# A change to a kernel

A Trainium2 kernel in Tile for eight cores. Each change is traced through the code before it is run; then its result is given, and at the end why.

## The inputs

From the reference program:

~~~python
D_MODEL = 1024
BATCH = 1
SEQ = 512
DEPTH = 1
D_MIX = D_MODEL
D_HGRN = D_MIX // 2
N_HGRN_HEADS = 4
HGRN_HEAD_DIM = D_HGRN // N_HGRN_HEADS
D_CONV = D_MIX - D_HGRN
N_CONV_GROUPS = 8
CONV_WIDTH = 31
D_FF = 2816
CHUNK = 64
ALPHA = (2.0 * DEPTH) ** 0.25
BETA = (8.0 * DEPTH) ** -0.25
LN_EPS = 1e-5
RMS_EPS = 1e-6
D_IN = 4 * D_HGRN + 2 * D_CONV
kernel_name = 'hgrn2_conformer_conv_hybrid_deepnorm'
_first_inputs = setup_float32
_narrow_inputs = setup_float32
~~~

The reference program's inputs, by name, type and shape, before any split over the cores:

~~~text
x: bfloat16 [1, 512, 1024]
ffn1_w_gate: bfloat16 [1, 1024, 2816]
ffn1_w_up: bfloat16 [1, 1024, 2816]
ffn1_w_down: bfloat16 [1, 2816, 1024]
ln1_g: bfloat16 [1, 1024]
ln1_b: bfloat16 [1, 1024]
w_in: bfloat16 [1, 1024, 3072]
lb_logits: bfloat16 [2, 512]
hgrn_norm_g: bfloat16 [1, 512]
conv_w: bfloat16 [1, 31, 1, 512]
conv_b: bfloat16 [1, 512]
conv_ln_g: bfloat16 [1, 512]
conv_ln_b: bfloat16 [1, 512]
w_out: bfloat16 [1, 1024, 1024]
ln2_g: bfloat16 [1, 1024]
ln2_b: bfloat16 [1, 1024]
ffn2_w_gate: bfloat16 [1, 1024, 2816]
ffn2_w_up: bfloat16 [1, 1024, 2816]
ffn2_w_down: bfloat16 [1, 2816, 1024]
ln3_g: bfloat16 [1, 1024]
ln3_b: bfloat16 [1, 1024]
~~~

## The kernel

This version passes the check below.

~~~python
from concourse import mybir, bass
F32 = mybir.dt.float32
I32 = mybir.dt.int32
BF = mybir.dt.bfloat16
U8 = mybir.dt.uint8
ACT = mybir.ActivationFunctionType
OP = mybir.AluOpType
ENG = mybir.EngineType
CORES = ("core_a", "core_b", "hbm")
GROUPS = [list(range(8))]
ALPHA = 2.0 ** 0.25
LN_EPS = 1e-5
RMS_EPS = 1e-6
NH = 2
TN = 512 // NH
TO = TN // 8
CH = 32
NC_ = TN // CH
FT = [(0, 128), (128, 128), (256, 96)]
def input_shard_spec():
    col = (None, None, CORES)
    row = (None, CORES, None)
    return {
        "ffn1_w_gate": col, "ffn1_w_up": col, "ffn1_w_down": row,
        "ffn2_w_gate": col, "ffn2_w_up": col, "ffn2_w_down": row,
    }
def kernel(tc, ins, outs):
    nc = tc.nc
    out = outs[0]
    pid = nc.partition_id()
    head = pid // 2
    from contextlib import ExitStack
    with ExitStack() as es:
        const = es.enter_context(tc.sbuf_pool(name="const", bufs=1))
        wts = es.enter_context(tc.sbuf_pool(name="wts", bufs=1))
        work = es.enter_context(tc.sbuf_pool(name="work", bufs=1))
        tmp = es.enter_context(tc.sbuf_pool(name="tmp", bufs=2))
        ps = es.enter_context(tc.psum_pool(name="ps", bufs=1))
        es.enter_context(tc.manual_schedule(engines={ENG.PE}))
        def psum(shape, dt, tag, bufs):
            return ps.tile(shape, dt, tag=tag, bufs=bufs, name=tag)
        def after(d, x):
            tc.add_manual_dep(d.ins, x.ins.name, mybir.DependencyInfo(mybir.DependencyClass.Sync, mybir.DependencyReason.DATA), reason="pace")
        xs = work.tile([128, 4, 1024], BF, name="xs")
        x_in = ins["x"][0].rearrange("(j p) d -> p j d", p=128)
        wg, wu, wd = [], [], []
        for f in (1, 2):
            wg.append(wts.tile([128, 8, 352], BF, name=f"wg{f}"))
            wu.append(wts.tile([128, 8, 352], BF, name=f"wu{f}"))
            wd.append(wts.tile([128, 3, 1024], BF, name=f"wd{f}"))
        win = wts.tile([128, 8, 512], BF, name="win")
        wo = wts.tile([128, 8, 1024], BF, name="wo")
        prm = const.tile([128, 128], BF, name="prm")
        gate = [ins[f"ffn{f}_w_gate"][0].rearrange("(a p) f -> p a f", p=128) for f in (1, 2)]
        up = [ins[f"ffn{f}_w_up"][0].rearrange("(a p) f -> p a f", p=128) for f in (1, 2)]
        w_in = ins["w_in"][0].rearrange("(a p) f -> p a f", p=128)
        w_out = ins["w_out"][0]
        warm = const.tile([128, 512], BF, name="warm")
        nc.vector.memset(warm[:], 0.0)
        dummy = const.tile([128, 1], F32, name="dummy")
        nc.scalar.activation(dummy[:], warm[:, 0:1], ACT.Silu)
        nc.sync.dma_start(out=xs[:, 0, :], in_=x_in[:, 0, :])
        nc.scalar.dma_start(out=xs[:, 1, :], in_=x_in[:, 1, :])
        for a in range(0, 8, 2):
            nc.sync.dma_start(out=wg[0][:, a:a + 2, :], in_=gate[0][:, a:a + 2, :])
        for a in range(0, 8, 2):
            nc.scalar.dma_start(out=wu[0][:, a:a + 2, :], in_=up[0][:, a:a + 2, :])
        for j in range(2, 4):
            nc.sync.dma_start(out=xs[:, j, :], in_=x_in[:, j, :])
        def load_down(i):
            f = i + 1
            d = ins[f"ffn{f}_w_down"][0]
            return [nc.sync.dma_start(out=wd[i][:, 0, :], in_=d[0:128, :]),
                    nc.sync.dma_start(out=wd[i][:, 1, :], in_=d[128:256, :]),
                    nc.sync.dma_start(out=wd[i][0:96, 2, :], in_=d[256:352, :])]
        load_down(0)
        for a in range(0, 8, 4):
            nc.sync.dma_start(out=win[:, a:a + 4, 0:128], in_=w_in[:, a:a + 4, bass.ds(head * 128 + 512, 128)])
        for k, base in ((2, 2048), (3, 2560), (0, 1536), (1, 1024)):
            nc.sync.dma_start(out=win[:, :, 256 + 64 * k:320 + 64 * k], in_=w_in[:, :, bass.ds(pid * 64 + base, 64)])
        for a in range(0, 8, 4):
            nc.sync.dma_start(out=win[:, a:a + 4, 128:256], in_=w_in[:, a:a + 4, bass.ds(head * 128, 128)])
        ident = const.tile([128, 128], BF, name="ident")
        nc.gpsimd.memset(ident[:], 0.0)
        nc.gpsimd.affine_select(out=ident[:], in_=ident[:], pattern=[[-1, 128]], compare_op=OP.not_equal, fill=1.0, base=0, channel_multiplier=1)
        nc.gpsimd.memset(prm[:], 0.0)
        r = 0
        row = {}
        def prow(n, rows, cols, src):
            nonlocal r
            row[n] = r
            nc.gpsimd.dma_start(out=prm[r:r + rows, cols], in_=src)
            r += rows
        full, lo, hi = slice(0, 128), slice(0, 64), slice(64, 128)
        for n in ("ln1_g", "ln1_b"):
            prow(n, 8, full, ins[n][0].rearrange("(m p) -> m p", p=128))
        prow("lb", 2, full, ins["lb_logits"][:, bass.ds(head * 128, 128)])
        prow("gam", 1, lo, ins["hgrn_norm_g"][0:1, bass.ds(pid * 64, 64)])
        prow("cb", 1, hi, ins["conv_b"][0:1, bass.ds(pid * 64, 64)])
        cw = ins["conv_w"][0, :, 0, bass.ds(pid * 64, 64)]
        prow("cw", 31, lo, cw)
        nc.gpsimd.dma_start(out=prm[row["cw"] + 1:row["cw"] + 32, hi], in_=cw)
        r += 1
        for n in ("conv_ln_g", "conv_ln_b"):
            prow(n, 8, hi, ins[n][0].rearrange("(m p) -> m p", p=64))
        for n in ("ln2_g", "ln2_b", "ln3_g", "ln3_b"):
            prow(n, 8, full, ins[n][0].rearrange("(m p) -> m p", p=128))
        hid = const.tile([128, 128], BF, name="hid")
        nc.vector.tensor_scalar(hid[:], ident[:], 0.5, None, OP.mult)
        id2 = const.tile([128, 64], BF, name="id2")
        nc.vector.tensor_copy(id2[0:64], ident[0:64, 0:64])
        nc.vector.tensor_copy(id2[64:128], ident[64:128, 64:128])
        ones_d = const.tile([128, 128], BF, name="ones_d")
        nc.gpsimd.memset(ones_d[:], 1.0 / 1024)
        ones_r = const.tile([128, 64], BF, name="ones_r")
        nc.gpsimd.memset(ones_r[0:64, :], 1.0 / 128)
        nc.gpsimd.memset(ones_r[64:128, :], 1.0 / 512)
        maskf = const.tile([128, 4, CH], F32, name="maskf")
        nc.gpsimd.memset(maskf[:], 1.0)
        nc.gpsimd.affine_select(out=maskf[:], in_=maskf[:], pattern=[[CH, 4], [1, CH]], compare_op=OP.is_ge, fill=0.0, base=0, channel_multiplier=-1)
        nc.gpsimd.affine_select(out=maskf[:], in_=maskf[:], pattern=[[-CH, 4], [0, CH]], compare_op=OP.is_ge, fill=0.0, base=0, channel_multiplier=1)
        mask = const.tile([128, 128], U8, name="mask")
        nc.gpsimd.tensor_copy(mask[:], maskf[:].rearrange("p a b -> p (a b)"))
        blk = const.tile([128, 4], BF, name="blk")
        nc.gpsimd.memset(blk[:], 1.0)
        nc.gpsimd.affine_select(out=blk[:], in_=blk[:], pattern=[[-CH, 4]], compare_op=OP.is_ge, fill=0.0, base=0, channel_multiplier=1)
        nc.gpsimd.affine_select(out=blk[:], in_=blk[:], pattern=[[CH, 4]], compare_op=OP.is_ge, fill=0.0, base=CH - 1, channel_multiplier=-1)
        scT = [const.tile([128, 128], BF, name=f"scT{j}") for j in range(4)]
        for t in scT:
            nc.gpsimd.memset(t[:], 0.0)
        ubuf = work.tile([128, 32 + 512], BF, name="ubuf")
        nc.gpsimd.memset(ubuf[:, 0:34], 0.0)
        d1 = [work.tile([128, TN], F32, name=f"d1{h}") for h in range(NH)]
        for t in d1:
            nc.gpsimd.memset(t[:], 0.0)
        la = work.tile([128, 17], F32, name="la")
        nc.gpsimd.memset(la[:, 0:1], 1.0)
        xT = work.tile([128, 8, 512], BF, name="xT")
        pv = const.tile([128, 128], F32, name="pv")
        ex = {}
        cdg = const.tile([128, 16, 64], BF, name="cdg")
        lbt = const.tile([128, 4], F32, name="lbt")
        hgam = const.tile([128, 1], F32, name="hgam")
        sc = {}
        def params():
            pp = psum([128, 128], BF, "misc", 2)
            nc.tensor.transpose(pp[:], prm[:], ident[:])
            nc.vector.tensor_copy(pv[:], pp[:])
            for n in ("ln1_g", "ln1_b", "ln2_g", "ln2_b", "ln3_g", "ln3_b"):
                ex[n] = const.tile([128, 8, TO], BF, name="ex_" + n)
                nc.gpsimd.tensor_copy(ex[n][:], pv[:, row[n]:row[n] + 8].unsqueeze(2).to_broadcast([128, 8, TO]))
            for n in ("conv_ln_g", "conv_ln_b"):
                ex[n] = const.tile([128, 8, TO], BF, name="ex_" + n)
                nc.gpsimd.tensor_copy(ex[n][64:128], pv[64:128, row[n]:row[n] + 8].unsqueeze(2).to_broadcast([64, 8, TO]))
            nc.vector.tensor_tensor(lbt[:, 0:1], pv[:, row["lb"]:row["lb"] + 1], pv[:, row["lb"] + 1:row["lb"] + 2], OP.subtract)
            nc.scalar.activation(lbt[:, 1:2], lbt[:, 0:1], ACT.Tanh, scale=0.5)
            nc.vector.tensor_scalar(lbt[:, 2:3], lbt[:, 1:2], -0.25, 0.25, OP.mult, OP.add)
            nc.vector.tensor_scalar(lbt[:, 3:4], lbt[:, 1:2], 0.25, 0.75, OP.mult, OP.add)
            nc.vector.tensor_scalar(lbt[:, 0:1], lbt[:, 1:2], 0.25, -0.25, OP.mult, OP.add)
            sc["fs"], sc["fb"], sc["nfs"] = lbt[:, 2:3], lbt[:, 3:4], lbt[:, 0:1]
            nc.vector.tensor_scalar(hgam[:], pv[:, row["gam"]:row["gam"] + 1], 0.5, None, OP.mult)
            sc["cb"] = pv[64:128, row["cb"]:row["cb"] + 1]
            cwh = const.tile([128, 16], F32, name="cwh")
            nc.vector.tensor_scalar(cwh[:], pv[:, row["cw"]:row["cw"] + 32:2], 0.5, None, OP.mult)
            nc.vector.tensor_tensor(cdg[:], id2[:].unsqueeze(1).to_broadcast([128, 16, 64]), cwh[:].unsqueeze(2).to_broadcast([128, 16, 64]), OP.mult)
        def a2a(name, src, shape, stream):
            dst = work.tile(shape, BF, name=name)
            with tc.collective(replica_groups=GROUPS, shared_outs=[dst[:]], sems=1, stream=stream) as cc:
                inc = cc.remote_dma_broadcast_einops(dst[:], src[:], remote_sem=cc.sems[0], rearrange="R p S f -> S p R f")
                cc.wait_inc(cc.sems[0], inc, acquire=[dst[:]])
            return dst
        def gather(name, src, shape, stream):
            dst = work.tile(shape, BF, name=name)
            with tc.collective(replica_groups=GROUPS, shared_outs=[dst[:]], sems=1, stream=stream) as cc:
                inc = cc.remote_dma_broadcast_einops(dst[:], src[:], remote_sem=cc.sems[0], repeat="R p f -> S p R f")
                cc.wait_inc(cc.sems[0], inc, acquire=[dst[:]])
            return dst
        def rsqrt(name, v):
            shape = list(v.shape)
            y = tmp.tile(shape, F32, name="rsy")
            a = tmp.tile(shape, F32, name="rsa")
            nc.vector.tensor_scalar(y[:].bitcast(I32), v[:].bitcast(I32), -0.5, float(0x5f375a86), OP.mult, OP.add)
            for _ in range(2):
                nc.vector.tensor_tensor(a[:], y[:], y[:], OP.mult)
                nc.vector.scalar_tensor_tensor(a[:], a[:], -0.5, v[:], OP.mult, OP.mult)
                nc.vector.scalar_tensor_tensor(y[:], a[:], 1.5, y[:], OP.add, OP.mult)
            return y
        def ffn_partial(i, h, rhs, streaming, res):
            hT = work.tile([128, 3, TN], BF, name=f"hT{i}{h}")
            def act(ft, g, u):
                cn = FT[ft][1]
                sl = tmp.tile([128, TN], BF, name="sl")
                nc.scalar.activation(sl[0:cn], g, ACT.Silu)
                res["mul"] = nc.vector.tensor_tensor(hT[0:cn, ft, :], sl[0:cn], u, OP.mult)
            if streaming:
                accs = []
                for w, tags in ((wg[i], ("gu", "gu", "y")), (wu[i], ("y", "misc", "misc"))):
                    acc = [psum([128, TN], F32, t, 2) for t in tags]
                    for m in range(8):
                        for ft, (c0, cn) in enumerate(FT):
                            nc.tensor.matmul(acc[ft][0:cn], lhsT=w[:, m, c0:c0 + cn], rhs=rhs(m), start=(m == 0), stop=(m == 7))
                    accs.append(acc)
                for ft, (c0, cn) in enumerate(FT):
                    act(ft, accs[0][ft][0:cn], accs[1][ft][0:cn])
                yield
            else:
                for ft, (c0, cn) in enumerate(FT):
                    pg = psum([128, 2, TN], F32, "gu", 2)
                    for w, dst in ((wg[i], 0), (wu[i], 1)):
                        for m in range(8):
                            nc.tensor.matmul(pg[0:cn, dst, :], lhsT=w[:, m, c0:c0 + cn], rhs=rhs(m), start=(m == 0), stop=(m == 7))
                    act(ft, pg[0:cn, 0, :], pg[0:cn, 1, :])
                    yield
            Y = work.tile([128, 8, 8, TO], BF, name=f"Y{i}{h}")
            Yv = Y[:].rearrange("p s m t -> p m s t")
            for m in range(0, 8, 2):
                py = psum([128, 2, 8, TO], F32, "y", 2)
                for mm in range(2):
                    for ft, (c0, cn) in enumerate(FT):
                        nc.tensor.matmul(py[:, mm], lhsT=wd[i][0:cn, ft, (m + mm) * 128:(m + mm + 1) * 128], rhs=hT[0:cn, ft, :], start=(ft == 0), stop=(ft == 2))
                nc.vector.tensor_copy(Yv[:, m], py[:, 0])
                nc.scalar.copy(Yv[:, m + 1], py[:, 1])
                if m < 6:
                    yield
            res["Y"] = Y
        def layer_norm(name, r_, add_psum, g, b, res):
            zz = work.tile([128, 8, 2, TO], BF, name="zz" + name)
            nc.vector.scalar_tensor_tensor(zz[:, :, 0, :], r_, ALPHA, add_psum, OP.mult, OP.add)
            nc.vector.tensor_tensor(zz[:, :, 1, :], zz[:, :, 0, :], zz[:, :, 0, :], OP.mult)
            yield
            st = psum([128, 2, TO], F32, "misc", 2)
            for m in range(8):
                nc.tensor.matmul(st[:], lhsT=ones_d[:], rhs=zz[:, m], start=(m == 0), stop=(m == 7))
            mu = work.tile([128, TO], F32, name="mu" + name)
            nc.scalar.copy(mu[:], st[:, 0])
            m2 = work.tile([128, TO], F32, name="m2" + name)
            nc.scalar.activation(m2[:], st[:, 0], ACT.Square)
            xn = work.tile([128, 8, TO], BF, name="xn" + name)
            nc.gpsimd.tensor_tensor(xn[:], zz[:, :, 0, :], mu[:].unsqueeze(1).to_broadcast([128, 8, TO]), OP.subtract)
            nc.gpsimd.tensor_tensor(xn[:], xn[:], g[:], OP.mult)
            var = work.tile([128, TO], F32, name="va" + name)
            nc.vector.tensor_tensor(var[:], st[:, 1], m2[:], OP.subtract)
            nc.vector.tensor_scalar(var[:], var[:], 0.0, LN_EPS, OP.max, OP.add)
            rs = rsqrt(name, var)
            xo = work.tile([128, 8, TO], BF, name="xo" + name)
            nc.vector.tensor_tensor(xo[:], xn[:], rs[:].unsqueeze(1).to_broadcast([128, 8, TO]), OP.mult)
            nc.vector.tensor_tensor(xo[:], xo[:], b[:], OP.add)
            res["xn"] = xo
        def reduce_ln(name, rx, r_, g, b, res):
            pz = psum([128, 8, TO], F32, "misc", 2)
            for R in range(8):
                nc.tensor.matmul(pz[:], lhsT=hid[:], rhs=rx[:, R, :], start=(R == 0), stop=(R == 7))
            yield from layer_norm(name, r_, pz[:], g, b, res)
        def views(X):
            v = X[:].rearrange("p r (m t) -> p m r t", m=8)
            return lambda m: v[:, m]
        state = {"T": None}
        pace = {}
        def half(h):
            st = f"s{h}"
            for j in range(2 * h, 2 * h + 2):
                for g in range(2):
                    pt = psum([128, 4, 128], BF, ("po", "pu")[g], 1)
                    for m in range(4):
                        nc.tensor.transpose(pt[:, m, :], xs[:, j, (g * 4 + m) * 128:(g * 4 + m + 1) * 128], ident[:])
                    nc.vector.tensor_copy(xT[:, g * 4:g * 4 + 4, j * 128:(j + 1) * 128], pt[:])
            yield "xT"
            res = {}
            yield from ffn_partial(0, h, lambda m: xT[:, m, h * TN:(h + 1) * TN], h == 0, res)
            xo = work.tile([128, 8, TO], BF, name=f"xo{h}")
            nc.vector.tensor_copy(xo[:], xT[:, :, bass.ds(pid * TO + h * TN, TO)])
            rx = a2a(f"rxa{h}", res["Y"][:].rearrange("p s m t -> p s (m t)"), [128, 8, 8 * TO], st)
            yield "RS1"
            yield from reduce_ln(f"a{h}", rx, xo[:], ex["ln1_g"], ex["ln1_b"], res)
            x1own = res["xn"]
            x1all = gather(f"x1all{h}", x1own[:].rearrange("p m t -> p (m t)"), [128, 8, 8 * TO], st)
            yield "AG1"
            rhs = views(x1all)
            t0 = h * TN
            def proj(c0, tag, bufs):
                p = psum([128, TN], F32, tag, bufs)
                for m in range(8):
                    i = nc.tensor.matmul(p[:], lhsT=win[:, m, c0:c0 + 128], rhs=rhs(m), start=(m == 0), stop=(m == 7))
                pace[(h, c0)] = i
                return p
            pf = proj(0, "gu", 2)
            tf = work.tile([128, TN], F32, name=f"tf{h}")
            nc.scalar.activation(tf[:], pf[:], ACT.Tanh, scale=0.5)
            F = work.tile([128, NC_, 2, CH // 2], F32, name=f"F{h}")
            Ff = F[:].rearrange("p c a t -> p (c a t)")
            nc.vector.tensor_scalar(Ff, tf[:], sc["fs"], sc["fb"], OP.mult, OP.add)
            k0 = work.tile([128, TN], F32, name=f"k0{h}")
            nc.gpsimd.tensor_scalar(k0[:], tf[:], sc["nfs"], sc["fs"], OP.mult, OP.add)
            d1v = d1[h][:].rearrange("p (a t) -> p a t", t=CH // 2)
            Fv = Ff.rearrange("p (a t) -> p a t", t=CH // 2)
            nc.vector.tensor_copy(d1v[:, :, 0:1], Fv[:, :, 0:1])
            nc.vector.memset(Fv[:, :, 0:1], 0.0)
            A = work.tile([128, NC_, 2, CH // 2], F32, name=f"A{h}")
            Af = A[:].rearrange("p c a t -> p (c a t)")
            nc.vector.tensor_tensor_scan(Af, Ff, d1[h][:], 0.0, OP.mult, OP.add)
            RA = work.tile([128, NC_, 2, CH // 2], F32, name=f"RA{h}")
            RAf = RA[:].rearrange("p c a t -> p (c a t)")
            nc.vector.reciprocal(RAf, Af)
            eq0 = work.tile([128, NC_, CH // 2], F32, name=f"eq0{h}")
            nc.vector.tensor_tensor(eq0[:], A[:, :, 0, :], RA[:, :, 0, CH // 2 - 1].unsqueeze(2).to_broadcast([128, NC_, CH // 2]), OP.mult)
            nc.vector.tensor_tensor(RA[:, :, 0, :], RA[:, :, 0, :], A[:, :, 0, CH // 2 - 1].unsqueeze(2).to_broadcast([128, NC_, CH // 2]), OP.mult)
            kh = work.tile([128, TN], BF, name=f"kh{h}")
            nc.vector.tensor_tensor(kh[:], k0[:], RAf, OP.mult)
            nc.gpsimd.tensor_copy(la[:, 1 + h * NC_:1 + (h + 1) * NC_], A[:, :, 1, CH // 2 - 1])
            rr = work.tile([128, NC_], F32, name=f"rr{h}")
            nc.gpsimd.tensor_tensor(rr[:], la[:, h * NC_:(h + 1) * NC_], A[:, :, 0, CH // 2 - 1], OP.mult)
            yield "f"
            pc = proj(384, "y", 2)
            tcg = work.tile([64, TN], F32, name=f"tcg{h}")
            nc.scalar.activation(tcg[:], pc[64:128, :], ACT.Tanh, scale=0.5)
            nc.vector.scalar_tensor_tensor(ubuf[0:64, 32 + t0:32 + t0 + TN], tcg[:], 1.0, pc[0:64, :], OP.add, OP.mult)
            n = TN if h < NH - 1 else TN - 1
            nc.gpsimd.tensor_copy(ubuf[64:128, 33 + t0:33 + t0 + n], ubuf[0:64, 32 + t0:32 + t0 + n])
            yield "c"
            pgi = proj(256, "gu", 2)
            vT = work.tile([128, TN], BF, name=f"vT{h}")
            nc.scalar.copy(vT[64:128, :], pgi[64:128, :])
            tg = work.tile([64, TN], F32, name=f"tg{h}")
            nc.scalar.activation(tg[:], pgi[0:64, :], ACT.Tanh, scale=0.5)
            gg = work.tile([64, TN], F32, name=f"gg{h}")
            nc.gpsimd.tensor_scalar(gg[:], tg[:], 1.0, hgam[0:64, :], OP.add, OP.mult)
            yield "gi"
            pq = proj(128, "y", 2)
            qh = work.tile([128, NC_, 2, CH // 2], BF, name=f"qh{h}")
            pqv = pq[:].rearrange("p (c a t) -> p c a t", c=NC_, a=2)
            nc.vector.tensor_tensor(qh[:, :, 0], eq0[:], pqv[:, :, 0], OP.mult)
            nc.vector.tensor_tensor(qh[:, :, 1], A[:, :, 1], pqv[:, :, 1], OP.mult)
            qhf = qh[:].rearrange("p c a t -> p (c a t)")
            yield "q"
            tx = work.tile([128, 8, 2, TO], BF, name=f"tx{h}")
            txv = tx[:].rearrange("p s k t -> p k s t")
            po = psum([64, TN], F32, "po", 1)
            NJ = TN // 128
            for j in range(NJ):
                tsl = slice(j * 128, (j + 1) * 128)
                pt = psum([128, 192], BF, "misc", 2)
                nc.tensor.transpose(pt[:, 128:192], vT[64:128, tsl], ident[64:128, 64:128])
                nc.tensor.transpose(pt[:, 0:128], kh[:, tsl], ident[:])
                psc = psum([128, 128], F32, "misc", 2)
                nc.tensor.matmul(psc[:], lhsT=kh[:, tsl], rhs=qhf[:, tsl], start=True, stop=True)
                kT = tmp.tile([128, 128], BF, name="kT")
                nc.scalar.copy(kT[:], pt[:, 0:128])
                v = tmp.tile([128, 64], BF, name="v")
                nc.vector.tensor_copy(v[:], pt[:, 128:192])
                vb = tmp.tile([128, 4, 64], BF, name="vb")
                nc.vector.tensor_tensor(vb[:], v[:].unsqueeze(1).to_broadcast([128, 4, 64]), blk[:].unsqueeze(2).to_broadcast([128, 4, 64]), OP.mult)
                s_ = scT[(h * NJ + j) % 4]
                nc.vector.copy_predicated(s_[:], mask[:], psc[:])
                if j == 0:
                    pcv = psum([128, TN], F32, "misc", 2)
                    for i in range(16):
                        o0 = 32 + t0 - 2 * (15 - i)
                        nc.tensor.matmul(pcv[64:128, :], lhsT=cdg[:, i, :], rhs=ubuf[:, o0:o0 + TN], start=(i == 0), stop=(i == 15))
                    cvv = pcv[64:128, :].rearrange("p (s t) -> p s t", t=TO)
                    nc.scalar.activation(txv[64:128, 0], cvv, ACT.Identity, bias=sc["cb"])
                    nc.scalar.activation(txv[64:128, 1], cvv, ACT.Square, bias=sc["cb"])
                pu = psum([128, 4, 64], F32, "pu", 1)
                nc.tensor.matmul(pu[:], lhsT=kT[:], rhs=vb[:], start=True, stop=True)
                nc.tensor.matmul(po[:, tsl], lhsT=v[:], rhs=s_[:], start=True, stop=False, skip_group_check=True)
                for c in range(4):
                    cc = j * 4 + c
                    T = tmp.tile([128, 64], F32, name="T", bufs=3)
                    carry = state["T"]
                    if carry is not None:
                        S = tmp.tile([128, 64], BF, name="S", bufs=3)
                        nc.scalar.activation(S[:], carry[:], ACT.Copy, scale=rr[:, cc:cc + 1])
                        nc.tensor.matmul(po[:, cc * CH:(cc + 1) * CH], lhsT=S[:], rhs=qhf[:, cc * CH:(cc + 1) * CH], start=False, stop=(c == 3), skip_group_check=True)
                        nc.vector.scalar_tensor_tensor(T[:], carry[:], rr[:, cc:cc + 1], pu[:, c, :], OP.mult, OP.add)
                    else:
                        nc.vector.tensor_copy(T[:], pu[:, c, :])
                    state["T"] = T
                yield "j"
            pov = po[:].rearrange("p (s t) -> p s t", t=TO)
            nc.scalar.activation(txv[0:64, 1], pov, ACT.Square)
            nc.vector.tensor_tensor(txv[0:64, 0], gg[:].rearrange("p (s t) -> p s t", t=TO), pov, OP.mult)
            rxm = a2a(f"rxm{h}", tx[:].rearrange("p s k t -> p s (k t)"), [128, 8, 2 * TO], st)
            yield "MX"
            rm = rxm[:].rearrange("p r (k t) -> p r k t", k=2)
            rmh = rxm[0:64].rearrange("p (a b) (k t) -> p b k a t", b=2, k=2)
            s1 = psum([128, 4, TO], F32, "misc", 2)
            for b in range(2):
                nc.tensor.matmul(s1[0:64], lhsT=ones_r[0:64, :], rhs=rmh[:, b, 1], start=(b == 0), stop=(b == 1))
            for R in range(8):
                nc.tensor.matmul(s1[64:128, 0:2], lhsT=ones_r[64:128, :], rhs=rm[64:128, R], start=(R == 0), stop=(R == 7))
            mx = work.tile([128, 8, TO], BF, name=f"mx{h}")
            vv = work.tile([128, 4, TO], F32, name=f"vv{h}")
            nc.gpsimd.memset(vv[64:128], 1.0)
            mu = work.tile([128, TO], F32, name=f"cmu{h}")
            m2 = work.tile([128, TO], F32, name=f"cm2{h}")
            nc.scalar.copy(mu[64:128], s1[64:128, 0])
            nc.scalar.activation(m2[64:128], s1[64:128, 0], ACT.Square)
            cn = work.tile([128, 8, TO], F32, name=f"cn{h}")
            c_ = cn[64:128]
            nc.gpsimd.tensor_tensor(c_, rm[64:128, :, 0], mu[64:128].unsqueeze(1).to_broadcast([64, 8, TO]), OP.subtract)
            nc.gpsimd.tensor_tensor(c_, c_, ex["conv_ln_g"][64:128], OP.mult)
            nc.vector.tensor_scalar(vv[0:64], s1[0:64], RMS_EPS, None, OP.add)
            nc.vector.tensor_tensor(vv[64:128, 0], s1[64:128, 1], m2[64:128], OP.subtract)
            nc.vector.tensor_scalar(vv[64:128, 0], vv[64:128, 0], 0.0, LN_EPS, OP.max, OP.add)
            rv = rsqrt("m", vv)
            cd = work.tile([128, 8, TO], F32, name=f"cd{h}")
            d_ = cd[64:128]
            nc.vector.tensor_tensor(d_, c_, rv[64:128, 0].unsqueeze(1).to_broadcast([64, 8, TO]), OP.mult)
            nc.vector.tensor_tensor(d_, d_, ex["conv_ln_b"][64:128], OP.add)
            nc.scalar.activation(mx[64:128], d_, ACT.Silu)
            nc.vector.tensor_tensor(mx[0:64].rearrange("p (a b) t -> p a b t", b=2), rmh[:, :, 0].rearrange("p b a t -> p a b t"), rv[0:64].unsqueeze(2).to_broadcast([64, 4, 2, TO]), OP.mult)
            yield "norm"
            p2 = psum([128, 8, TO], F32, "misc", 2)
            for m in range(8):
                for R in range(8):
                    nc.tensor.matmul(p2[:, m], lhsT=wo[:, R, m * 128:(m + 1) * 128], rhs=mx[:, R, :], start=(R == 0), stop=(R == 7))
            yield from layer_norm(f"b{h}", x1own[:], p2[:], ex["ln2_g"], ex["ln2_b"], res)
            x2own = res["xn"]
            x2all = gather(f"x2all{h}", x2own[:].rearrange("p m t -> p (m t)"), [128, 8, 8 * TO], st)
            yield "AG2"
            yield from ffn_partial(1, h, views(x2all), False, res)
            rx = a2a(f"rxc{h}", res["Y"][:].rearrange("p s m t -> p s (m t)"), [128, 8, 8 * TO], st)
            yield "RS2"
            yield from reduce_ln(f"c{h}", rx, x2own[:], ex["ln3_g"], ex["ln3_b"], res)
            xn = res["xn"]
            pf_ = psum([128, 2, 128], BF, "misc", 2)
            for m in range(8):
                j, i = divmod(m, 2)
                nc.tensor.transpose(pf_[32 * j:32 * j + TO, i, :], xn[:, m, :], ident[:], tile_position=(0, 32 * j))
            x3 = work.tile([128, 2, 128], BF, name=f"x3{h}")
            nc.vector.tensor_copy(x3[:], pf_[:])
            fin = gather(f"fin{h}", x3[:].rearrange("p i f -> p (i f)"), [128, 8, 256], st)
            for j in range(4):
                dst = out[0, h * TN:(h + 1) * TN, j * 256:(j + 1) * 256].rearrange("(r t) f -> t r f", t=TO)
                nc.sync.dma_start(out=dst, in_=fin[32 * j:32 * j + 32])
        pw = psum([128, 512], F32, "gu", 2)
        for _ in range(12):
            nc.tensor.matmul(pw[:, 0:256], lhsT=warm[:, 0:128], rhs=warm[:, 0:256], start=True, stop=True)
        g = [half(0), half(1)]
        def go(h, n=1):
            for _ in range(n):
                next(g[h], None)
        go(0)
        go(0)
        go(1)
        go(0, 4)
        params()
        go(1, 2)
        go(0)
        go(1)
        go(0)
        go(1, 4)
        go(0, 2)
        go(1)
        go(0)
        go(1)
        go(0)
        late = []
        for a in range(0, 8, 2):
            for k in range(2):
                d = nc.sync.dma_start(out=wo[64 * k:64 * k + 64, a:a + 2, :], in_=w_out[512 * k + 64 * a:512 * k + 64 * a + 128, :].rearrange("(a p) f -> p a f", p=64))
                late.append((d, pace[(0, 0)]))
        go(0, 2)
        go(1, 4)
        for a in range(0, 8, 4):
            late.append((nc.sync.dma_start(out=wg[1][:, a:a + 4, :], in_=gate[1][:, a:a + 4, :]), pace[(0, 128)]))
            late.append((nc.sync.dma_start(out=wu[1][:, a:a + 4, :], in_=up[1][:, a:a + 4, :]), pace[(0, 128)]))
        for d in load_down(1):
            late.append((d, pace[(1, 128)]))
        for d, x in late:
            after(d, x)
        go(0)
        go(1, 1)
        go(0)
        go(1, 1)
        go(1)
        go(0)
        go(0)
        go(1)
        go(1)
        go(0, 1)
        go(1)
        go(0, 6)
        go(1, 3)
        go(0)
        go(1, 1)
        go(0)
        go(1, 20)
~~~

## The check

Each version is built for the chip and then run in the instruction-level simulator with its race detector on. The run must end, and the outputs must be finite and agree with the reference within bounds. A version can fail by a data race, a semaphore race, a deadlock, NaN or inf, wrong values, a read of memory that it has not written, or a refusal by the build. The simulator fills memory that was never written with NaN and refuses most reads of bytes that still belong to an earlier tile. Tile gives a tile its slot at its first write; tiles of one tag take their slots in the order in which the code first writes them, while other ready work may be reordered; a deadlock over slots is found when the kernel is built.

## Change 1, to the kernel above

~~~diff
--- before.py
+++ after.py
@@ -11,7 +11,7 @@
 ALPHA = 2.0 ** 0.25
 LN_EPS = 1e-5
 RMS_EPS = 1e-6
-NH = 2
+NH = 4
 TN = 512 // NH
 TO = TN // 8
 CH = 32
@@ -24,6 +24,9 @@
         "ffn1_w_gate": col, "ffn1_w_up": col, "ffn1_w_down": row,
         "ffn2_w_gate": col, "ffn2_w_up": col, "ffn2_w_down": row,
     }
+ORDER = "0011001123101022213220010030320320310111103213212212021032333231320310302003211103011322212021333232313323"
+LATE = [11, 15, 16, 17, 19, 20, 21, 26, 27, 28, 29, 32, 35, 36, 40, 41, 43, 47, 49]
+PARAMS = 4
 def kernel(tc, ins, outs):
     nc = tc.nc
     out = outs[0]
@@ -59,21 +62,19 @@
         nc.vector.memset(warm[:], 0.0)
         dummy = const.tile([128, 1], F32, name="dummy")
         nc.scalar.activation(dummy[:], warm[:, 0:1], ACT.Silu)
+        def load_down(i):
+            d = ins[f"ffn{i + 1}_w_down"][0]
+            return [(wd[i][:, 0, :], d[0:128, :]), (wd[i][:, 1, :], d[128:256, :]), (wd[i][0:96, 2, :], d[256:352, :])]
         nc.sync.dma_start(out=xs[:, 0, :], in_=x_in[:, 0, :])
-        nc.scalar.dma_start(out=xs[:, 1, :], in_=x_in[:, 1, :])
-        for a in range(0, 8, 2):
-            nc.sync.dma_start(out=wg[0][:, a:a + 2, :], in_=gate[0][:, a:a + 2, :])
-        for a in range(0, 8, 2):
-            nc.scalar.dma_start(out=wu[0][:, a:a + 2, :], in_=up[0][:, a:a + 2, :])
+        for w, src in ((wg[0], gate[0]), (wu[0], up[0])):
+            for a in range(0, 8, 2):
+                eng = (nc.sync, nc.scalar)[a // 2 % 2]
+                eng.dma_start(out=w[:, a:a + 2, :], in_=src[:, a:a + 2, :])
+        nc.sync.dma_start(out=xs[:, 1, :], in_=x_in[:, 1, :])
+        for o_, i_ in load_down(0):
+            nc.sync.dma_start(out=o_, in_=i_)
         for j in range(2, 4):
             nc.sync.dma_start(out=xs[:, j, :], in_=x_in[:, j, :])
-        def load_down(i):
-            f = i + 1
-            d = ins[f"ffn{f}_w_down"][0]
-            return [nc.sync.dma_start(out=wd[i][:, 0, :], in_=d[0:128, :]),
-                    nc.sync.dma_start(out=wd[i][:, 1, :], in_=d[128:256, :]),
-                    nc.sync.dma_start(out=wd[i][0:96, 2, :], in_=d[256:352, :])]
-        load_down(0)
         for a in range(0, 8, 4):
             nc.sync.dma_start(out=win[:, a:a + 4, 0:128], in_=w_in[:, a:a + 4, bass.ds(head * 128 + 512, 128)])
         for k, base in ((2, 2048), (3, 2560), (0, 1536), (1, 1024)):
@@ -143,7 +144,7 @@
         hgam = const.tile([128, 1], F32, name="hgam")
         sc = {}
         def params():
-            pp = psum([128, 128], BF, "misc", 2)
+            pp = psum([128, 128], BF, "misc", 3)
             nc.tensor.transpose(pp[:], prm[:], ident[:])
             nc.vector.tensor_copy(pv[:], pp[:])
             for n in ("ln1_g", "ln1_b", "ln2_g", "ln2_b", "ln3_g", "ln3_b"):
@@ -163,6 +164,9 @@
             cwh = const.tile([128, 16], F32, name="cwh")
             nc.vector.tensor_scalar(cwh[:], pv[:, row["cw"]:row["cw"] + 32:2], 0.5, None, OP.mult)
             nc.vector.tensor_tensor(cdg[:], id2[:].unsqueeze(1).to_broadcast([128, 16, 64]), cwh[:].unsqueeze(2).to_broadcast([128, 16, 64]), OP.mult)
+        last = [None]
+        def mark(i):
+            last[0] = i
         def a2a(name, src, shape, stream):
             dst = work.tile(shape, BF, name=name)
             with tc.collective(replica_groups=GROUPS, shared_outs=[dst[:]], sems=1, stream=stream) as cc:
@@ -193,34 +197,33 @@
                 nc.scalar.activation(sl[0:cn], g, ACT.Silu)
                 res["mul"] = nc.vector.tensor_tensor(hT[0:cn, ft, :], sl[0:cn], u, OP.mult)
             if streaming:
-                accs = []
-                for w, tags in ((wg[i], ("gu", "gu", "y")), (wu[i], ("y", "misc", "misc"))):
-                    acc = [psum([128, TN], F32, t, 2) for t in tags]
+                ga, gb = psum([128, 2, 2, TN], F32, "gu", 2), psum([128, 2, 2, TN], F32, "gu", 2)
+                acc = [ga[:, 0], ga[:, 1], gb[:, 0]]
+                for k, w in enumerate((wg[i], wu[i])):
                     for m in range(8):
                         for ft, (c0, cn) in enumerate(FT):
-                            nc.tensor.matmul(acc[ft][0:cn], lhsT=w[:, m, c0:c0 + cn], rhs=rhs(m), start=(m == 0), stop=(m == 7))
-                    accs.append(acc)
+                            mark(nc.tensor.matmul(acc[ft][0:cn, k], lhsT=w[:, m, c0:c0 + cn], rhs=rhs(m), start=(m == 0), stop=(m == 7), skip_group_check=True))
                 for ft, (c0, cn) in enumerate(FT):
-                    act(ft, accs[0][ft][0:cn], accs[1][ft][0:cn])
+                    act(ft, acc[ft][0:cn, 0], acc[ft][0:cn, 1])
                 yield
             else:
                 for ft, (c0, cn) in enumerate(FT):
                     pg = psum([128, 2, TN], F32, "gu", 2)
                     for w, dst in ((wg[i], 0), (wu[i], 1)):
                         for m in range(8):
-                            nc.tensor.matmul(pg[0:cn, dst, :], lhsT=w[:, m, c0:c0 + cn], rhs=rhs(m), start=(m == 0), stop=(m == 7))
+                            mark(nc.tensor.matmul(pg[0:cn, dst, :], lhsT=w[:, m, c0:c0 + cn], rhs=rhs(m), start=(m == 0), stop=(m == 7)))
                     act(ft, pg[0:cn, 0, :], pg[0:cn, 1, :])
                     yield
-            Y = work.tile([128, 8, 8, TO], BF, name=f"Y{i}{h}")
+            Y = tmp.tile([128, 8, 8, TO], BF, name="Y", bufs=4)
             Yv = Y[:].rearrange("p s m t -> p m s t")
-            for m in range(0, 8, 2):
-                py = psum([128, 2, 8, TO], F32, "y", 2)
-                for mm in range(2):
+            for m in range(0, 8, 4):
+                py = psum([128, 4, 8, TO], F32, "y", 2)
+                for mm in range(4):
                     for ft, (c0, cn) in enumerate(FT):
-                        nc.tensor.matmul(py[:, mm], lhsT=wd[i][0:cn, ft, (m + mm) * 128:(m + mm + 1) * 128], rhs=hT[0:cn, ft, :], start=(ft == 0), stop=(ft == 2))
-                nc.vector.tensor_copy(Yv[:, m], py[:, 0])
-                nc.scalar.copy(Yv[:, m + 1], py[:, 1])
-                if m < 6:
+                        mark(nc.tensor.matmul(py[:, mm], lhsT=wd[i][0:cn, ft, (m + mm) * 128:(m + mm + 1) * 128], rhs=hT[0:cn, ft, :], start=(ft == 0), stop=(ft == 2)))
+                nc.vector.tensor_copy(Yv[:, m:m + 2], py[:, 0:2])
+                nc.scalar.copy(Yv[:, m + 2:m + 4], py[:, 2:4])
+                if m < 4:
                     yield
             res["Y"] = Y
         def layer_norm(name, r_, add_psum, g, b, res):
@@ -228,7 +231,7 @@
             nc.vector.scalar_tensor_tensor(zz[:, :, 0, :], r_, ALPHA, add_psum, OP.mult, OP.add)
             nc.vector.tensor_tensor(zz[:, :, 1, :], zz[:, :, 0, :], zz[:, :, 0, :], OP.mult)
             yield
-            st = psum([128, 2, TO], F32, "misc", 2)
+            st = psum([128, 2, TO], F32, "misc", 3)
             for m in range(8):
                 nc.tensor.matmul(st[:], lhsT=ones_d[:], rhs=zz[:, m], start=(m == 0), stop=(m == 7))
             mu = work.tile([128, TO], F32, name="mu" + name)
@@ -247,7 +250,7 @@
             nc.vector.tensor_tensor(xo[:], xo[:], b[:], OP.add)
             res["xn"] = xo
         def reduce_ln(name, rx, r_, g, b, res):
-            pz = psum([128, 8, TO], F32, "misc", 2)
+            pz = psum([128, 8, TO], F32, "misc", 3)
             for R in range(8):
                 nc.tensor.matmul(pz[:], lhsT=hid[:], rhs=rx[:, R, :], start=(R == 0), stop=(R == 7))
             yield from layer_norm(name, r_, pz[:], g, b, res)
@@ -255,15 +258,13 @@
             v = X[:].rearrange("p r (m t) -> p m r t", m=8)
             return lambda m: v[:, m]
         state = {"T": None}
-        pace = {}
         def half(h):
             st = f"s{h}"
-            for j in range(2 * h, 2 * h + 2):
-                for g in range(2):
-                    pt = psum([128, 4, 128], BF, ("po", "pu")[g], 1)
-                    for m in range(4):
-                        nc.tensor.transpose(pt[:, m, :], xs[:, j, (g * 4 + m) * 128:(g * 4 + m + 1) * 128], ident[:])
-                    nc.vector.tensor_copy(xT[:, g * 4:g * 4 + 4, j * 128:(j + 1) * 128], pt[:])
+            pt = psum([128, 8, 128], BF, "y", 2)
+            for m in range(8):
+                mark(nc.tensor.transpose(pt[:, m, :], xs[:, h, m * 128:(m + 1) * 128], ident[:]))
+            nc.vector.tensor_copy(xT[:, 0:4, h * 128:(h + 1) * 128], pt[:, 0:4])
+            nc.vector.tensor_copy(xT[:, 4:8, h * 128:(h + 1) * 128], pt[:, 4:8])
             yield "xT"
             res = {}
             yield from ffn_partial(0, h, lambda m: xT[:, m, h * TN:(h + 1) * TN], h == 0, res)
@@ -278,14 +279,14 @@
             rhs = views(x1all)
             t0 = h * TN
             def proj(c0, tag, bufs):
-                p = psum([128, TN], F32, tag, bufs)
+                p = psum([128, 2, TN], F32, tag, bufs)[:, 0]
                 for m in range(8):
-                    i = nc.tensor.matmul(p[:], lhsT=win[:, m, c0:c0 + 128], rhs=rhs(m), start=(m == 0), stop=(m == 7))
-                pace[(h, c0)] = i
+                    i = nc.tensor.matmul(p, lhsT=win[:, m, c0:c0 + 128], rhs=rhs(m), start=(m == 0), stop=(m == 7))
+                mark(i)
                 return p
             pf = proj(0, "gu", 2)
             tf = work.tile([128, TN], F32, name=f"tf{h}")
-            nc.scalar.activation(tf[:], pf[:], ACT.Tanh, scale=0.5)
+            nc.scalar.activation(tf[:], pf, ACT.Tanh, scale=0.5)
             F = work.tile([128, NC_, 2, CH // 2], F32, name=f"F{h}")
             Ff = F[:].rearrange("p c a t -> p (c a t)")
             nc.vector.tensor_scalar(Ff, tf[:], sc["fs"], sc["fb"], OP.mult, OP.add)
@@ -310,7 +311,7 @@
             rr = work.tile([128, NC_], F32, name=f"rr{h}")
             nc.gpsimd.tensor_tensor(rr[:], la[:, h * NC_:(h + 1) * NC_], A[:, :, 0, CH // 2 - 1], OP.mult)
             yield "f"
-            pc = proj(384, "y", 2)
+            pc = proj(384, "gu", 2)
             tcg = work.tile([64, TN], F32, name=f"tcg{h}")
             nc.scalar.activation(tcg[:], pc[64:128, :], ACT.Tanh, scale=0.5)
             nc.vector.scalar_tensor_tensor(ubuf[0:64, 32 + t0:32 + t0 + TN], tcg[:], 1.0, pc[0:64, :], OP.add, OP.mult)
@@ -325,64 +326,61 @@
             gg = work.tile([64, TN], F32, name=f"gg{h}")
             nc.gpsimd.tensor_scalar(gg[:], tg[:], 1.0, hgam[0:64, :], OP.add, OP.mult)
             yield "gi"
-            pq = proj(128, "y", 2)
+            pq = proj(128, "gu", 2)
             qh = work.tile([128, NC_, 2, CH // 2], BF, name=f"qh{h}")
-            pqv = pq[:].rearrange("p (c a t) -> p c a t", c=NC_, a=2)
+            pqv = pq.rearrange("p (c a t) -> p c a t", c=NC_, a=2)
             nc.vector.tensor_tensor(qh[:, :, 0], eq0[:], pqv[:, :, 0], OP.mult)
             nc.vector.tensor_tensor(qh[:, :, 1], A[:, :, 1], pqv[:, :, 1], OP.mult)
             qhf = qh[:].rearrange("p c a t -> p (c a t)")
             yield "q"
             tx = work.tile([128, 8, 2, TO], BF, name=f"tx{h}")
             txv = tx[:].rearrange("p s k t -> p k s t")
-            po = psum([64, TN], F32, "po", 1)
-            NJ = TN // 128
-            for j in range(NJ):
-                tsl = slice(j * 128, (j + 1) * 128)
-                pt = psum([128, 192], BF, "misc", 2)
-                nc.tensor.transpose(pt[:, 128:192], vT[64:128, tsl], ident[64:128, 64:128])
-                nc.tensor.transpose(pt[:, 0:128], kh[:, tsl], ident[:])
-                psc = psum([128, 128], F32, "misc", 2)
-                nc.tensor.matmul(psc[:], lhsT=kh[:, tsl], rhs=qhf[:, tsl], start=True, stop=True)
-                kT = tmp.tile([128, 128], BF, name="kT")
-                nc.scalar.copy(kT[:], pt[:, 0:128])
-                v = tmp.tile([128, 64], BF, name="v")
-                nc.vector.tensor_copy(v[:], pt[:, 128:192])
-                vb = tmp.tile([128, 4, 64], BF, name="vb")
-                nc.vector.tensor_tensor(vb[:], v[:].unsqueeze(1).to_broadcast([128, 4, 64]), blk[:].unsqueeze(2).to_broadcast([128, 4, 64]), OP.mult)
-                s_ = scT[(h * NJ + j) % 4]
-                nc.vector.copy_predicated(s_[:], mask[:], psc[:])
-                if j == 0:
-                    pcv = psum([128, TN], F32, "misc", 2)
-                    for i in range(16):
-                        o0 = 32 + t0 - 2 * (15 - i)
-                        nc.tensor.matmul(pcv[64:128, :], lhsT=cdg[:, i, :], rhs=ubuf[:, o0:o0 + TN], start=(i == 0), stop=(i == 15))
-                    cvv = pcv[64:128, :].rearrange("p (s t) -> p s t", t=TO)
-                    nc.scalar.activation(txv[64:128, 0], cvv, ACT.Identity, bias=sc["cb"])
-                    nc.scalar.activation(txv[64:128, 1], cvv, ACT.Square, bias=sc["cb"])
-                pu = psum([128, 4, 64], F32, "pu", 1)
-                nc.tensor.matmul(pu[:], lhsT=kT[:], rhs=vb[:], start=True, stop=True)
-                nc.tensor.matmul(po[:, tsl], lhsT=v[:], rhs=s_[:], start=True, stop=False, skip_group_check=True)
-                for c in range(4):
-                    cc = j * 4 + c
-                    T = tmp.tile([128, 64], F32, name="T", bufs=3)
-                    carry = state["T"]
-                    if carry is not None:
-                        S = tmp.tile([128, 64], BF, name="S", bufs=3)
-                        nc.scalar.activation(S[:], carry[:], ACT.Copy, scale=rr[:, cc:cc + 1])
-                        nc.tensor.matmul(po[:, cc * CH:(cc + 1) * CH], lhsT=S[:], rhs=qhf[:, cc * CH:(cc + 1) * CH], start=False, stop=(c == 3), skip_group_check=True)
-                        nc.vector.scalar_tensor_tensor(T[:], carry[:], rr[:, cc:cc + 1], pu[:, c, :], OP.mult, OP.add)
-                    else:
-                        nc.vector.tensor_copy(T[:], pu[:, c, :])
-                    state["T"] = T
-                yield "j"
-            pov = po[:].rearrange("p (s t) -> p s t", t=TO)
+            pcv = psum([128, TN], F32, "misc", 3)
+            for i in range(16):
+                o0 = 32 + t0 - 2 * (15 - i)
+                mark(nc.tensor.matmul(pcv[64:128, :], lhsT=cdg[:, i, :], rhs=ubuf[:, o0:o0 + TN], start=(i == 0), stop=(i == 15)))
+            cvv = pcv[64:128, :].rearrange("p (s t) -> p s t", t=TO)
+            nc.scalar.activation(txv[64:128, 0], cvv, ACT.Identity, bias=sc["cb"])
+            nc.scalar.activation(txv[64:128, 1], cvv, ACT.Square, bias=sc["cb"])
+            yield "conv"
+            mix = psum([128, 512], F32, "mix", 1)
+            po = mix[0:64, 0:TN]
+            pu = mix[:, 256:512].rearrange("p (c v) -> p c v", c=4)
+            pt = psum([128, 192], BF, "misc", 3)
+            nc.tensor.transpose(pt[:, 128:192], vT[64:128, :], ident[64:128, 64:128])
+            nc.tensor.transpose(pt[:, 0:128], kh[:], ident[:])
+            psc = psum([128, 128], F32, "misc", 3)
+            mark(nc.tensor.matmul(psc[:], lhsT=kh[:], rhs=qhf, start=True, stop=True))
+            kT = work.tile([128, 128], BF, name=f"kT{h}")
+            nc.scalar.copy(kT[:], pt[:, 0:128])
+            v = work.tile([128, 64], BF, name=f"v{h}")
+            nc.vector.tensor_copy(v[:], pt[:, 128:192])
+            s_ = scT[h]
+            nc.vector.copy_predicated(s_[:], mask[:], psc[:])
+            yield "M1"
+            for c in range(4):
+                mark(nc.tensor.matmul(pu[:, c], lhsT=kT[c * CH:(c + 1) * CH, :], rhs=v[c * CH:(c + 1) * CH, :], start=True, stop=True, tile_position=(c * CH, 0), skip_group_check=True))
+            mark(nc.tensor.matmul(po, lhsT=v[:], rhs=s_[:], start=True, stop=False, skip_group_check=True))
+            yield "U"
+            for c in range(4):
+                T = tmp.tile([128, 64], F32, name="T", bufs=3)
+                carry = state["T"]
+                if carry is not None:
+                    S = tmp.tile([128, 64], BF, name="S", bufs=3)
+                    nc.scalar.activation(S[:], carry[:], ACT.Copy, scale=rr[:, c:c + 1])
+                    mark(nc.tensor.matmul(po[:, c * CH:(c + 1) * CH], lhsT=S[:], rhs=qhf[:, c * CH:(c + 1) * CH], start=False, stop=(c == 3), skip_group_check=True))
+                    nc.vector.scalar_tensor_tensor(T[:], carry[:], rr[:, c:c + 1], pu[:, c, :], OP.mult, OP.add)
+                else:
+                    nc.vector.tensor_copy(T[:], pu[:, c, :])
+                state["T"] = T
+            pov = po.rearrange("p (s t) -> p s t", t=TO)
             nc.scalar.activation(txv[0:64, 1], pov, ACT.Square)
             nc.vector.tensor_tensor(txv[0:64, 0], gg[:].rearrange("p (s t) -> p s t", t=TO), pov, OP.mult)
             rxm = a2a(f"rxm{h}", tx[:].rearrange("p s k t -> p s (k t)"), [128, 8, 2 * TO], st)
             yield "MX"
             rm = rxm[:].rearrange("p r (k t) -> p r k t", k=2)
             rmh = rxm[0:64].rearrange("p (a b) (k t) -> p b k a t", b=2, k=2)
-            s1 = psum([128, 4, TO], F32, "misc", 2)
+            s1 = psum([128, 4, TO], F32, "misc", 3)
             for b in range(2):
                 nc.tensor.matmul(s1[0:64], lhsT=ones_r[0:64, :], rhs=rmh[:, b, 1], start=(b == 0), stop=(b == 1))
             for R in range(8):
@@ -409,10 +407,10 @@
             nc.scalar.activation(mx[64:128], d_, ACT.Silu)
             nc.vector.tensor_tensor(mx[0:64].rearrange("p (a b) t -> p a b t", b=2), rmh[:, :, 0].rearrange("p b a t -> p a b t"), rv[0:64].unsqueeze(2).to_broadcast([64, 4, 2, TO]), OP.mult)
             yield "norm"
-            p2 = psum([128, 8, TO], F32, "misc", 2)
+            p2 = psum([128, 8, TO], F32, "misc", 3)
             for m in range(8):
                 for R in range(8):
-                    nc.tensor.matmul(p2[:, m], lhsT=wo[:, R, m * 128:(m + 1) * 128], rhs=mx[:, R, :], start=(R == 0), stop=(R == 7))
+                    mark(nc.tensor.matmul(p2[:, m], lhsT=wo[:, R, m * 128:(m + 1) * 128], rhs=mx[:, R, :], start=(R == 0), stop=(R == 7)))
             yield from layer_norm(f"b{h}", x1own[:], p2[:], ex["ln2_g"], ex["ln2_b"], res)
             x2own = res["xn"]
             x2all = gather(f"x2all{h}", x2own[:].rearrange("p m t -> p (m t)"), [128, 8, 8 * TO], st)
@@ -422,66 +420,36 @@
             yield "RS2"
             yield from reduce_ln(f"c{h}", rx, x2own[:], ex["ln3_g"], ex["ln3_b"], res)
             xn = res["xn"]
-            pf_ = psum([128, 2, 128], BF, "misc", 2)
+            fin = gather(f"fin{h}", xn[:].rearrange("p m t -> p (m t)"), [128, 8, 8 * TO], st)
+            yield "fin"
+            fr = tmp.tile([128, 8, 8, TO], BF, name="fr")
+            fv = fin[:].rearrange("p r (m t) -> p m r t", m=8)
+            nc.vector.tensor_copy(fr[:, 0:4], fv[:, 0:4])
+            nc.scalar.copy(fr[:, 4:8], fv[:, 4:8])
+            pt = psum([128, 8, 128], BF, "y", 2)
             for m in range(8):
-                j, i = divmod(m, 2)
-                nc.tensor.transpose(pf_[32 * j:32 * j + TO, i, :], xn[:, m, :], ident[:], tile_position=(0, 32 * j))
-            x3 = work.tile([128, 2, 128], BF, name=f"x3{h}")
-            nc.vector.tensor_copy(x3[:], pf_[:])
-            fin = gather(f"fin{h}", x3[:].rearrange("p i f -> p (i f)"), [128, 8, 256], st)
-            for j in range(4):
-                dst = out[0, h * TN:(h + 1) * TN, j * 256:(j + 1) * 256].rearrange("(r t) f -> t r f", t=TO)
-                nc.sync.dma_start(out=dst, in_=fin[32 * j:32 * j + 32])
-        pw = psum([128, 512], F32, "gu", 2)
+                mark(nc.tensor.transpose(pt[:, m, :], fr[:, m].rearrange("p r t -> p (r t)"), ident[:]))
+            x3 = tmp.tile([128, 1024], BF, name="x3")
+            nc.vector.tensor_copy(x3[:, 0:512], pt[:, 0:4].rearrange("p m f -> p (m f)"))
+            nc.scalar.copy(x3[:, 512:1024], pt[:, 4:8].rearrange("p m f -> p (m f)"))
+            nc.sync.dma_start(out=out[0, t0:t0 + TN, :], in_=x3[:])
+        pw = psum([128, 4, 8, TO], F32, "y", 2)
         for _ in range(12):
-            nc.tensor.matmul(pw[:, 0:256], lhsT=warm[:, 0:128], rhs=warm[:, 0:256], start=True, stop=True)
-        g = [half(0), half(1)]
-        def go(h, n=1):
-            for _ in range(n):
-                next(g[h], None)
-        go(0)
-        go(0)
-        go(1)
-        go(0, 4)
-        params()
-        go(1, 2)
-        go(0)
-        go(1)
-        go(0)
-        go(1, 4)
-        go(0, 2)
-        go(1)
-        go(0)
-        go(1)
-        go(0)
+            nc.tensor.matmul(pw[:, 0:2], lhsT=warm[:, 0:128], rhs=warm[:, 0:256], start=True, stop=True)
         late = []
         for a in range(0, 8, 2):
             for k in range(2):
-                d = nc.sync.dma_start(out=wo[64 * k:64 * k + 64, a:a + 2, :], in_=w_out[512 * k + 64 * a:512 * k + 64 * a + 128, :].rearrange("(a p) f -> p a f", p=64))
-                late.append((d, pace[(0, 0)]))
-        go(0, 2)
-        go(1, 4)
-        for a in range(0, 8, 4):
-            late.append((nc.sync.dma_start(out=wg[1][:, a:a + 4, :], in_=gate[1][:, a:a + 4, :]), pace[(0, 128)]))
-            late.append((nc.sync.dma_start(out=wu[1][:, a:a + 4, :], in_=up[1][:, a:a + 4, :]), pace[(0, 128)]))
-        for d in load_down(1):
-            late.append((d, pace[(1, 128)]))
-        for d, x in late:
-            after(d, x)
-        go(0)
-        go(1, 1)
-        go(0)
-        go(1, 1)
-        go(1)
-        go(0)
-        go(0)
-        go(1)
-        go(1)
-        go(0, 1)
-        go(1)
-        go(0, 6)
-        go(1, 3)
-        go(0)
-        go(1, 1)
-        go(0)
-        go(1, 20)
+                late.append((wo[64 * k:64 * k + 64, a:a + 2, :], w_out[512 * k + 64 * a:512 * k + 64 * a + 128, :].rearrange("(a p) f -> p a f", p=64)))
+        for a in range(0, 8, 2):
+            late.append((wg[1][:, a:a + 2, :], gate[1][:, a:a + 2, :]))
+            late.append((wu[1][:, a:a + 2, :], up[1][:, a:a + 2, :]))
+        late += load_down(1)
+        g = [half(h) for h in range(NH)]
+        for i, h in enumerate(ORDER):
+            if i == PARAMS:
+                params()
+            next(g[int(h)], None)
+            for _ in range(LATE.count(i)):
+                o_, i_ = late.pop(0)
+                after(nc.sync.dma_start(out=o_, in_=i_), last[0])
+        assert not late
~~~

### Trace

1. The hunks, in order.
 - `NH = 4` gives TN=128, TO=16, NC_=4; `ORDER`, `LATE` and `PARAMS` are new.
 - The loads are reordered, and `load_down` now returns address pairs.
 - The `misc` tag goes from 2 to 3 buffers; `mark` stores the last PE instruction.
 - The streaming FFN packs three accumulators into `ga` and `gb` (tag `gu`). `Y` moves to `tmp` with 4 buffers, and `py` covers four m.
 - The input transposes move to tag `y`; `proj` uses only `gu`.
 - The mixer becomes one 128-token block, with a convolution stage and tile `mix` (`po` plus `pu`); `vb` is gone.
 - The output is gathered, then transposed locally and stored in one DMA.
 - The schedule becomes a loop over `ORDER`, with the late loads inside it.

2. PSUM space. `ga` is 2·2·128·4 = 2048 bytes, one bank. `py`, and `pt` at 8·128·2, are also 2048 bytes. `mix` is 512 fp32, 2048 bytes. Banks: gu 2 + y 2 + misc 3 + mix 1 = 8. That fits exactly, because `po` and `pu` no longer exist as tags.

3. Does `ORDER` finish every generator? Half 0 has the stages xT, gates, Y, RS1, pz, AG1, f, c, gi, q, conv, M1, U, MX, norm, p2, AG2, three gates, Y, RS2, pz, fin, end: 25. The other halves have three gate stages in the first FFN: 27 each. The sum is 25+81=106.
 - Half 0 runs at indices 0,1,4,5,11,13,21,22,24,25,27,30,33,36,41,52,55,66,69,71,73,74,80,82,91: 25.
 - Half 1 runs at 2,3,6,7,10,12,17,23,35,37,38,39,40,44,47,50,54,63,68,77,78,79,83,84,89,93,101: 27.
 - Half 2 starts at 8 and ends at 104; half 3 starts at 9 and ends at 105, each with 27. Every output store is issued.

4. Order between halves. The f stages fall at 21, 35, 43, 56, so `la` column 4h is written before half h reads it; the last column is 16 of 17. The c stages are 22, 37, 46, 58 and the conv stages 27, 40, 51, 62, so each convolution follows its own and the preceding c. For h=0 the reads begin at column 2, and `ubuf[:, 0:34]` is zeroed. For h=3 the final column is 32+384+127=543 of 544. MX runs at 36, 50, 61, 70, so `state["T"]` passes in token order. `params()` runs before index 4 and the first `ex` use is at 11.

5. Late loads: 8 for wo, 8 for wg/wu and 3 for down make 19, and `LATE` has 19 distinct indices. The eighth is 26, before the first `wo` read at 52. The sixteenth is 41, before the first `wg[1]` read at 66. The last is 49, before `wd[1]` at 73. `last[0]` is already set at 11 and names an earlier PE instruction, so the added dependency points backwards and closes no cycle.

6. Slot deadlock. `mix` has one slot and is first written in U, at 33, 47, 57, 67; the preceding MX stages are 36, 50, 61. Each writer comes after its predecessor's last read. The `misc` tiles `pt` and `psc` are both evacuated in M1 without needing a later matmul, and pz, st, s1 and p2 are read in the stage that writes them. `Y` is written four times before index 73 reuses a slot, long after RS1 of half 0 in code. Whether that slot's release covers the local end of the remote send is inside the builder, so it is left open. No circular wait is visible.

7. Streaming FFN: `ga, gb = psum([128, 2, 2, TN], ...)`, `acc = [ga[:, 0], ga[:, 1], gb[:, 0]]`. For k=0, acc[0] is columns 0–127 and acc[1] columns 256–383 of the same bank. Both have cn=128, so both cover all four quadrants. Do their groups overlap in time? The loop is `for m` outside and `for ft` inside, so yes.
 - m=0, ft0, start=True: the bank's bits clear, columns 0–127 are written and their bits set.
 - m=0, ft1, start=True: the Trainium skill (PSUM) says `first_mm` clears the bits of the whole 2 KiB bank on the quadrants written. The bits of columns 0–127 clear; the data stays.
 - m=1, ft0, start=False: the bits are clear, so the product overwrites the m=0 partial sum and sets the bits.
 - m=1, ft1: its bits are set, so it adds.
 - m=2..7: both add. At the end acc[0] holds the sum over m=1..7 and acc[1] the sum over m=0..7.
 For k=1 the same happens at columns 128–255 and 384–511: ft1's start clears the bits of ft0's up accumulator, which loses its m=0 product. The finished gate data survives, since only bits clear. `gb` holds one open group at a time and is right.

8. Does anything undo this? `skip_group_check=True` on that matmul silences a group check; it does not change `start`. No zero memset with startless matmuls is used. PE order is program order, so the loss occurs on every schedule. The passing code gave the three concurrent accumulators separate tiles, hence separate banks. Consequence: for tokens 0–127, 128 of each core's 352 hidden features lack input features 0–127 in both gate and up. `act` multiplies the two, and the result enters x1 and all later work. It is finite.

9. New `pu` matmuls: `lhsT=kT[c * CH:(c + 1) * CH, :]`, `tile_position=(c * CH, 0)`, with all four outputs in `mix` across 128 partitions. The operands' partition starts 0, 32, 64, 96 match the tile positions, so placement is legal. They are four different row tiles writing one bank in the same quadrants, back to back. The Trainium skill (PSUM) says two TensorE writes from different row tiles of one tiling mode into one bank × quadrant raise a collision, and queue order does not separate them. On the chip this is a fault; whether the race detector models writes within the PE is not shown by the code. As for bits, each `pu` group is a single complete matmul, and `po` then clears bits only; its own accumulations follow its start with no other start in between. The values there are right.

10. Output path: `fin[p, r, m*16+t]` is copied to `fr[p, m, r, t]` and transposed to row r*16+t, column m*128+p. That matches `out[0, t0:t0+128, :]` with token r·16+t, and `xo` takes `pid*TO + h*TN`. Closed.

11. Weighing. The lost m=0 partial sum of step 7 is met first and is certain on every schedule. The row-tile collision of step 9 comes later and would be reported as a race only if the detector follows it. The remaining doubt is size: the FFN branch is scaled by 0.5 beside ALPHA·x, so a loose bound might hide the error. The forecast is finite wrong values.

Verdict before the run: it gives wrong values (chance of passing: 17 in 100).

### Result

The version failed with a data race.

~~~text
concourse.bass_interp.WorkerRaceCondition: Worker process crashed during simulation: 1 (exit code 1), 3 (exit code 1), 5 (exit code 1), 6 (exit code 1), 8 (exit code 1)
Worker 1 raised bass_rust.PsumBankConflict: PSUM bank conflict (core 0): PE WRITE(mix_872) and the earlier PE WRITE(mix_872) both use PSUM bank 7, partitions 0-31, and nothing orders them: the earlier instruction is PE instruction #842 and engine PE is only synchronized with PE instructions through #800. PSUM collision: two Tensor Engine matmuls from different row tiles (stationary operands at SBUF partitions 0 and 32, tiling mode 32x128) write the same PSUM bank quadrant (partitions 0-127 and 0-127) without ordering. The PE array runs different row tiles of one tiling mode concurrently; on tr [cut]
Prior Instruction I-936 :  PE Matmult wait:S[DVE_88]>=83 out=[dt.float32@mix_872_set+256:[[512, 128], [1, 64]]] in=[dt.bfloat16@v0_880_set:[[64, 32], [1, 64]], dt.bfloat16@kT0_878_set:[[128, 32], [1, 128]]] start_tensor_calc=True stop_tensor_calc=True tile_size=(32, 128) tile_position=(0, 0) ldweights=False  layer=timed_kernel
Current Instruction I-937 :  PE Matmult out=[dt.float32@mix_872_set+320:[[512, 128], [1, 64]]] in=[dt.bfloat16@v0_880_set+2048:[[64, 32], [1, 64]], dt.bfloat16@kT0_878_set+4096:[[128, 32], [1, 128]]] start_tensor_calc=True stop_tensor_calc=True tile_size=(32, 128) tile_position=(32, 0) ldweights=False  layer=timed_kernel
Prior Instruction Traceback:
File "kernel.py", line 451, in kernel
next(g[int(h)], None)
File "kernel.py", line 362, in half
mark(nc.tensor.matmul(pu[:, c], lhsT=kT[c * CH:(c + 1) * CH, :], rhs=v[c * CH:(c + 1) * CH, :], start=True, stop=True, tile_position=(c * CH, 0), skip_group_check=True))
~~~

## Trying a fix

Step 9 found it: I-936 and I-937 are `pu` matmuls c=0 and c=1, row tiles 0 and 32, in `mix`, bank 7. One full-height product over block-masked `v` needs no second row tile. Step 7's interleaved `ga` groups are separated too, through the `y` tag.

~~~diff
--- before.py
+++ after.py
@@ -198,6 +198,5 @@
                 res["mul"] = nc.vector.tensor_tensor(hT[0:cn, ft, :], sl[0:cn], u, OP.mult)
             if streaming:
-                ga, gb = psum([128, 2, 2, TN], F32, "gu", 2), psum([128, 2, 2, TN], F32, "gu", 2)
-                acc = [ga[:, 0], ga[:, 1], gb[:, 0]]
+                acc = [psum([128, 2, TN], F32, t, 2) for t in ("gu", "gu", "y")]
                 for k, w in enumerate((wg[i], wu[i])):
                     for m in range(8):
@@ -356,9 +355,10 @@
             v = work.tile([128, 64], BF, name=f"v{h}")
             nc.vector.tensor_copy(v[:], pt[:, 128:192])
+            vb = tmp.tile([128, 4, 64], BF, name="vb")
+            nc.vector.tensor_tensor(vb[:], v[:].unsqueeze(1).to_broadcast([128, 4, 64]), blk[:].unsqueeze(2).to_broadcast([128, 4, 64]), OP.mult)
             s_ = scT[h]
             nc.vector.copy_predicated(s_[:], mask[:], psc[:])
             yield "M1"
-            for c in range(4):
-                mark(nc.tensor.matmul(pu[:, c], lhsT=kT[c * CH:(c + 1) * CH, :], rhs=v[c * CH:(c + 1) * CH, :], start=True, stop=True, tile_position=(c * CH, 0), skip_group_check=True))
+            mark(nc.tensor.matmul(pu, lhsT=kT[:], rhs=vb[:], start=True, stop=True, skip_group_check=True))
             mark(nc.tensor.matmul(po, lhsT=v[:], rhs=s_[:], start=True, stop=False, skip_group_check=True))
             yield "U"
~~~

All writes to `mix` now use the full height of the array, and `blk` zeroes the rows outside each 32-token block, so the sums stay the same. Each streaming accumulator has its own bank with one open group. The banks still total 8; the extra `y` tile is read in its own stage, before `py` needs a slot. `vb` takes 1024 bytes. A later collective or slot fault could still be hidden, which is the main doubt. Chance of passing: 77 in 100.

The patched version passed the check.

The run confirms that the two hunks together pass, simulated only and not run on a chip. It does not test one alone, so what the `ga`/`gb` hunk does for the values is unproven. The patch cures the race. It gives up the short row-tile products and brings `vb` back, and one streaming accumulator moves from `gu` to `y`. A new bank per row tile has no room, with all 8 banks taken by the tags.

## Why change 1 failed

The deciding rule is in the Trainium skill's PSUM page and in the message: different row tiles of one tiling mode may not write one bank and quadrant at once, and software must order them. Program order on PE is not enough. Before the change, one full-height matmul over `vb` wrote all of `pu`, so no second row tile touched its bank.

The fault is not the simulator's alone: on trn2 the skill measured error 1004 for such writes at four or more fp32 columns, and these write 64.

The trace in hindsight. Step 9 found the pair and the rule, then set it aside: "whether the race detector models writes within the PE is not shown by the code". Step 11 therefore ranked it below step 7. The check is stated to run with a race detector, and the skill calls this collision a hardware error, so it should have been ranked first. A value mismatch can be seen only after the run has ended; a race can stop the run earlier.

Step 7's fault follows from the printed code and the skill's zero-region rule. The failing run stopped before any output comparison, so the effect on the outputs was not seen. The patched version lacks the fault: each of its three streaming tiles holds a gate group and then an up group, never two open at once.

To carry over. When a change splits a matmul over row tiles, by the partitions at which its operands start, check that no two row tiles of one tiling mode write the same PSUM bank and quadrant unordered. Rank a race the detector would report ahead of wrong values, which are seen only once the run ends.
